# A change to a kernel

A Trainium2 kernel in raw Bass. Each change is traced through the code before it is run; then its result is given, and at the end why.

## The inputs

From the reference program:

~~~python
D_MODEL = 1024
BATCH = 1
SEQ = 1024
DEPTH = 1
DEC_BATCH = 8
DEC_SEQ = 4
PAST_LEN = 1024
PAGE_SIZE = 128
MIX_WIDTH = D_MODEL
GLA_WIDTH = MIX_WIDTH // 2
GLA_HEADS = 4
GLA_DV = GLA_WIDTH // GLA_HEADS
GLA_DK = GLA_DV // 2
GLA_KEY = GLA_HEADS * GLA_DK
GLA_GATE_RANK = 16
GLA_GATE_TAU = 16.0
GLA_CHUNK = 64
DSA_WIDTH = MIX_WIDTH - GLA_WIDTH
DSA_HEADS = 8
DSA_HEAD_DIM = DSA_WIDTH // DSA_HEADS
DSA_KV_HEADS = 2
DSA_KV_WIDTH = DSA_KV_HEADS * DSA_HEAD_DIM
IDX_HEADS = 4
IDX_DIM = 64
TOPK_MAX = 256
Q_BLOCK = 128
N_GROUPS = 4
EXPERTS_PER_GROUP = 4
N_EXPERTS = N_GROUPS * EXPERTS_PER_GROUP
TOP_K_IN_GROUP = 2
D_EXPERT = 256
EPS = 1e-6
IN_SIZES = (GLA_KEY, GLA_KEY, GLA_WIDTH, GLA_GATE_RANK, GLA_WIDTH,
            DSA_WIDTH, DSA_KV_WIDTH, DSA_KV_WIDTH, IDX_HEADS * IDX_DIM, IDX_DIM, IDX_HEADS)
IN_TOTAL = sum(IN_SIZES)
kernel_name = "hymba_gla_dsa_hmoe_adaln_step"
_gather_rows = jax.vmap(lambda a, i: a[i])
~~~

The reference program's inputs, by name, type and shape:

~~~text
x_prompt: float32 [1, 1024, 1024]
x_sample: float32 [8, 4, 1024]
cache_k: float32 [1, 80, 128, 2, 64]
cache_v: float32 [1, 80, 128, 2, 64]
cache_idx_k: float32 [1, 80, 128, 64]
state_gla: float32 [1, 8, 4, 64, 128]
page_table: int32 [8, 8]
c_prompt: float32 [1, 1024]
c_sample: float32 [8, 1024]
w_ada: float32 [1, 1024, 6144]
b_ada: float32 [1, 6144]
norm1_g: float32 [1, 1024]
w_in: float32 [1, 1024, 2644]
w_gla_gate2: float32 [1, 16, 256]
b_gla_gate: float32 [1, 256]
gla_norm_g: float32 [1, 128]
w_out: float32 [1, 1024, 1024]
norm2_g: float32 [1, 1024]
w_route_group: float32 [1, 1024, 4]
b_route_group: float32 [1, 4]
w_route_expert: float32 [1, 1024, 16]
b_route_expert: float32 [1, 16]
w_exp_gate: float32 [1, 16, 1024, 256]
w_exp_up: float32 [1, 16, 1024, 256]
w_exp_down: float32 [1, 16, 256, 1024]
final_norm_g: float32 [1024]
~~~

## The kernel

This version passes the check below. Parts that the changes do not touch are left out, as marked.

~~~python
from contextlib import ExitStack
import numpy as np
import concourse.bass as bass
from concourse import mybir
F32 = mybir.dt.float32
F16 = mybir.dt.float16
BF16 = mybir.dt.bfloat16
U16 = mybir.dt.uint16
I32 = mybir.dt.int32
ALU = mybir.AluOpType
ACT = mybir.ActivationFunctionType
AX = mybir.AxisListType
P = 128
D = 1024
KT = D // P
SEQ = 1024
NSEQ = 8
DT = 4
NS = NSEQ * DT
NT = SEQ // P
TILES = NT + 1
TOK = SEQ + NS
# ... lines 23 to 35 left out
NE, EG, DE = 16, 4, 256
BLOCKS = (2 * TOK - NE) // P + NE
SLOTS = BLOCKS * P
# ... lines 39 to 46 left out
W_SLOTS, W_SLOT = 3, 6144
def rows(i):
    return P if i < NT else NS
def cols(i):
    return slice(i * P, i * P + rows(i))
TOKEN_CHUNKS = [(0, 512), (512, 512), (1024, NS)]
def constants():
    s, t = np.arange(P)[:, None], np.arange(P)[None, :]
    n = np.arange(NS)
    same = n[:, None] // DT == n[None, :] // DT
    parts = {
# ... lines 58 to 61 left out
        "ones": np.ones((P, P)),
        "samp_rows": np.concatenate([(s == DT * (4 * half + t // 32) + t % DT) for half in range(2)], axis=1),
        "sel4": (s % NS == np.arange(NS)[None, :]),
        "samp_s_le_t": np.pad(same & (n[:, None] <= n[None, :]), ((0, P - NS), (0, 0))),
        "samp_hidden": np.pad(BIG * ~(same & (n[None, :] <= n[:, None])), ((0, P - NS), (0, 0))),
        "seq_row": np.pad(n[:, None] // DT == np.arange(NSEQ)[None, :], ((0, P - NS), (0, 0))),
        "seq_col": np.broadcast_to((n[None, :] // DT == np.arange(NSEQ)[:, None]).reshape(1, -1), (P, NSEQ * NS)),
# ... lines 69 to 74 stand in the diff
        "place_no": np.broadcast_to(np.arange(P)[None, :], (P, P)),
        "is_token": P * np.arange(TILES)[None, :] + s < TOK,
        "first": np.broadcast_to(np.arange(EG, 0, -1)[None, :], (P, EG)),
        "low_bits": np.broadcast_to([2.0 ** (LOW_BITS - 1 - i) for i in range(LOW_BITS)], (P, LOW_BITS)),
        "eps": np.full((P, 1), EPS),
        "one": np.ones((P, 1)),
    }
    place, at = {}, 0
# ... lines 83 to 85 left out
    table = np.concatenate([np.asarray(a, np.float32) for a in parts.values()], axis=1)
    bits = np.broadcast_to(np.array([1 << (30 - i) for i in range(HIGH_BITS)] + [P - 1], np.int32), (P, HIGH_BITS + 1))
    return np.ascontiguousarray(table), place, np.ascontiguousarray(bits)
def projections():
# ... lines 90 to 92 left out
    first = len(jobs)
# ... lines 94 to 102 left out
    return jobs, first, second, third
# ... lines 104 to 106 left out
        self.engine, self.sem, self.n = engine, sem, 0
    def did(self, instruction):
        instruction.then_inc(self.sem, 1)
        self.n += 1
        return self.n
    def wait(self, n=None):
        self.engine.wait_ge(self.sem, self.n if n is None else n)
def hybrid_decoder_step(nc, place, a, a_out):
    jobs, first_gla, first_gr, first_dq = projections()
    n_jobs = len(jobs)
# ... lines 117 to 123 stand in the diff
        def sem(name):
            return ctx.enter_context(nc.semaphore(name))
        def sems(name, n):
            return [sem(f"{name}{i}") for i in range(n)]
        n_const = sum(w for _, w in place.values())
        const = sb("const", [P, n_const])
        def K(name, r=P):
            at, w = place[name]
            return const[0:r, at:at + w]
        bits = sb("bits", [P, HIGH_BITS + 1], I32)
        pages = sb("pages", [1, NSEQ * PAGES], I32)
# ... lines 135 to 146 left out
        REP, HT, W, KS, G = 0, 7168, 15616, 23808, 38208
        END = G + 10944
        mem = sb("mem", [P, END])
        def at(offset, *shape, r=P):
            n = int(np.prod(shape))
            assert offset + n <= END
            v = mem[0:r, offset:offset + n]
            if len(shape) == 1:
                return v
            names = "abcd"[:len(shape)]
            return v.rearrange(f"p ({' '.join(names)}) -> p {' '.join(names)}",
                               **{names[i]: shape[i] for i in range(1, len(shape))})
# ... lines 159 to 162 left out
        h_t = at(HT, KT, TOK)
        w_dsa = at(W, KT, 580)
        x_in = [at(REP + i * D if i < 7 else W + 5120 + (i - 7) * D, D) for i in range(TILES)]
        w_slot = [at(W, KT, 512), at(W + 4096, KT, 512)]
        dkv = at(KS, TILES, 256)
        dk_t = at(KS + 2304, TOK)
        ik_t = at(KS + 3360, TOK)
        iq_t = at(KS + 4416, 2, TOK)
        ik_rows = at(KS + 6528, TILES, HD)
        glr_t = at(KS + 7104, TOK, r=16)
# ... lines 173 to 208 left out
        psum = ctx.enter_context(nc.psum_tensor("psum", [P, 8, 512], F32))
# ... lines 210 to 274 left out
        w_out = at(W, KT, D)
        gate_a = at(REP, 2, D)
        shift2 = at(REP + 2048, 2, D)
        gain2 = at(REP + 4096, 2, D)
        norm2 = at(REP + 6144, D)
        x1 = at(KS, TILES, D)
        x_again = at(G, 2, D)
        h2 = at(G + 2048, 2, D)
        h2_t = at(G + 4096, 2, KT, P)
        h2_sq = at(G + 6144, D)
        R0 = KS + TILES * D
# ... lines 286 to 301 left out
        ended = at(R0 + 1344, BLOCKS, NE)
        expert_f = at(R0 + 1856, BLOCKS)
        slot_i = sb("slot_i", [P, 2 * TILES], I32)
        expert_i = sb("expert_i", [1, BLOCKS], I32)
        w_at_i = sb("w_at_i", [1, BLOCKS], I32)
        is_new_i = sb("is_new_i", [1, BLOCKS], I32)
        slot_low = at(G + 4096, 2 * TILES, P)
        slot_block = at(G + 6400, 2 * TILES, BLOCKS)
        pair_low = at(R0 + 1888, 2 * TILES)
        pair_block = at(R0 + 1906, 2 * TILES)
        w_at_f = at(R0 + 1924, BLOCKS)
        assert R0 + 1924 + BLOCKS <= G
        low_i = sb("low_i", [P, 2 * TILES], I32)
        ids_i = sb("ids_i", [P, BLOCKS], I32)
        W_DOWN = 2 * KT * DE
        gate_up_at = lambda off: mem[:, bass.ds(off, W_DOWN)].rearrange("p (n k f) -> p n k f", n=2, k=KT)
        down_at = lambda off: mem[:, bass.ds(off + W_DOWN, 2 * D)].rearrange("p (m d) -> p m d", m=2)
        E0 = W_SLOT * W_SLOTS
        x_slot = at(E0, 2, D)
# ... lines 321 to 323 left out
        hid = at(G + 512, 2, DE)
        hid_t = at(G + 1024, 2, 2, P)
        y_rows = at(G + 1536, 2, D)
        y_a = at(0, TILES, D)
        y_b = at(TILES * D, TILES, D)
        assert 2 * TILES * D <= KS
# ... lines 330 to 336 stand in the diff
        top_t = sb("top_t", [P, 7], I32)
        top_try = sb("top_try", [P, 7], I32)
        top_keep = sb("top_keep", [P, 7], I32)
        top_keep_f = sb("top_keep_f", [P, 7])
        top_low = sb("top_low", [P, 7])
# ... lines 342 to 375 left out
        s_mix_g = sem("s_mix_g")
        s_rep2_loaded = sem("s_rep2_loaded")
        s_dq_samp = sem("s_dq_samp")
        s_slots_known = sem("s_slots_known")
        s_ids_known = sem("s_ids_known")
# ... lines 381 to 386 stand in the diff
        s_state_mid = sem("s_state_mid")
        s_o = sem("s_o")
        s_kv = sem("s_kv")
        s_mix_g_turned = sem("s_mix_g_turned")
        s_k_seq_t = sem("s_k_seq_t")
# ... lines 392 to 430 left out
        s_ys = sems("s_y_stored", 2)
# ... lines 432 to 436 left out
        s_yp = sems("s_y_of_tiles", (TILES + 1) // 2)
# ... lines 438 to 444 left out
        turns = [(k, slot, b) for k, (pair, n) in enumerate(groups) for slot in range(2) for b in range(pair[slot] + 1)]
# ... lines 446 to 461 left out
        def load_pages(engine, b, found, name, to, loaded):
            cache = a[name][0]
            for p, page in enumerate(found[b]):
                rows_of_page = cache[bass.ds(page, 1)]
                rows_of_page = rows_of_page.rearrange("a p d -> (a p) d" if len(rows_of_page.shape) == 3 else "a p n d -> (a p) (n d)")
                engine.dma_start(to[:, b % RING, p, :], rows_of_page).then_inc(loaded[b % RING], 16)
        @block.sync
        def _(sp):
# ... lines 470 to 487 left out
            def load_x(k):
                if k % 2 == 0 and k // 2 < TILES // 3:
                    for i in range(3 * (k // 2), 3 * (k // 2) + 3):
                        sp.dma_start(x_in[i][0:rows(i), :], x_dram(i)).then_inc(s_x[k // 2], 16)
# ... lines 492 to 546 left out
            for i in range(TILES):
# ... lines 548 to 551 left out
                sp.dma_start(x_again[0:rows(i), i % 2, :], x_dram(i)).then_inc(s_x[i % 2], 16)
            we = {n: a[n][0] for n in ("w_exp_gate", "w_exp_up", "w_exp_down")}
            def load_gate_up(j, e, to, needed):
                for n, name in enumerate(("w_exp_gate", "w_exp_up")):
                    sp.dma_start(gate_up_at(to)[:, n], we[name][bass.ds(e, 1)].rearrange("e (p k) f -> (e p) k f", k=KT),
                                 **needed).then_inc(s_ew[j % W_SLOTS], 16)
            def load_down(j, e, to, needed):
                sp.dma_start(down_at(to), we["w_exp_down"][bass.ds(e, 1)].rearrange("e (p c) d -> (e p) c d", c=2),
# ... lines 560 to 565 left out
            for j in range(1, BLOCKS):
                e = sp.value_load(expert_i[0:1, j:j + 1], min_val=0, max_val=NE - 1)
                to = sp.value_load(w_at_i[0:1, j:j + 1], min_val=0, max_val=W_SLOT * (W_SLOTS - 1))
                is_new = sp.value_load(is_new_i[0:1, j:j + 1], min_val=0, max_val=1)
                if j >= W_SLOTS:
                    sp.wait_ge(s_gate_up, j - W_SLOTS + 1)
                load_gate_up(j, e, to, {"cond": is_new})
# ... lines 573 to 578 stand in the diff
                sp.dma_start(y, y_b[0:rows(i), i, :]).then_inc(s_yout, 16)
            sp.wait_ge(s_yout, 16 * TILES)
        @block.gpsimd
        def _(pool):
            own = Own(pool, s_own_pool)
            def rep_rows(dst, chunk, loaded):
                c = slice(chunk * D, (chunk + 1) * D)
                pool.dma_start(dst[:, 0, :], m_dram[0:1, c].to_broadcast([P, D])).then_inc(loaded, 16)
# ... lines 587 to 597 left out
            pool.tensor_scalar(iw_sel, K("sel4"), iw_col[:, 0:1], None, ALU.mult).then_inc(s_iw_sel, 1)
# ... lines 599 to 616 left out
            own.did(pool.memset(reset16[:, SEQ:TOK:DT], 0.0))
# ... lines 618 to 620 left out
            own.did(pool.tensor_copy(score[0], K("future")))
            pool.tensor_copy(score[1][:, P:2 * P], K("future"))
# ... lines 623 to 625 left out
            for j in range(2):
                pool.tensor_tensor(q_own[:, :, j, :], gq_t[:, j, SEQ:TOK].unsqueeze(1).to_broadcast([P, NSEQ, NS]),
                                   K("seq_col").rearrange("p (b t) -> p b t", b=NSEQ), ALU.mult)
            pool.wait_ge(s_gla_k_kept, TILES)
            for b in range(NSEQ):
                last = pool.tensor_scalar(k_own[:, b, :], k_rows[0:NS, NT % 2, :, :].rearrange("p j c -> p (j c)"),
                                          K("seq_row", NS)[:, b:b + 1], None, ALU.mult)
# ... lines 633 to 647 left out
            for n in range(2):
                for g in range(GQ):
                    head = (n * GQ + g) * DT
                    last = pool.tensor_copy(dq_samp[n * HD:(n + 1) * HD, :, head:head + DT],
                                            dq_t[n * HD:(n + 1) * HD, g, SEQ:TOK].rearrange("p (b t) -> p b t", t=DT))
# ... lines 653 to 663 left out
            pool.dma_start(norm2, a["norm2_g"].to_broadcast([P, D])).then_inc(s_rep2_loaded, 16)
            for i in range(TILES):
                pool.wait_ge(s_h2, i + 1)
                pool.dma_start(h2_dram[i * P:i * P + rows(i), :], h2[0:rows(i), i % 2, :]).then_inc(s_h2d[i % 2], 16)
# ... lines 668 to 670 left out
            def gather_x(j):
                pool.indirect_dma_start(x_slot[:, j % 2, :], None, h2_dram, bass.IndirectOffsetOnAxis(ids_i[:, j:j + 1], axis=0)).then_inc(s_xs[j % 2], 16)
# ... lines 673 to 676 left out
            pool.dma_start(final_g, a["final_norm_g"].unsqueeze(0).to_broadcast([P, D])).then_inc(s_tailw, 16)
            GATHERED_BEFORE = 2
            for j in range(BLOCKS + GATHERED_BEFORE):
                if j + GATHERED_BEFORE < BLOCKS:
                    pool.wait_ge(s_x_slot_turned, j + 1)
                    gather_x(j + GATHERED_BEFORE)
# ... lines 683 to 696 stand in the diff
        def _(pe):
            ident = K("ident")
            own = Own(pe, s_own_pe)
            pe.wait_ge(s_const, 48)
            pe.wait_ge(s_csig, 1)
# ... lines 702 to 705 left out
            def ada_products(ring, n_pass, k):
# ... lines 707 to 709 left out
                for c in range(4):
                    w = ring[slot][0:P if k < KT else 1, c * ADA_C:(c + 1) * ADA_C]
                    x = c_t[:, k, :] if k < KT else K("ones", 1)[:, 0:QUAD]
                    mm = pe.matmul(psum[QUAD * c:QUAD * (c + 1), 2, :], x, w, start=(k == 0), stop=(k == KT))
                mm.then_inc(s_ada_used, 1)
            def turn_x_tile(i):
# ... lines 716 to 718 left out
                for k in range(KT):
                    t = pe.transpose(psum[:, (0 if i % 2 else 6) + k // 4, (k % 4) * rows(i):(k % 4 + 1) * rows(i)],
                                     x_in[i][0:rows(i), k * P:(k + 1) * P], ident[0:rows(i), 0:rows(i)])
# ... lines 722 to 730 left out
            def project(n):
                kind, i, c = jobs[n]
# ... lines 733 to 735 left out
                if kind in ("tm_dsa", "gv", "gr"):
                    if n == 0:
                        pe.wait_ge(s_w_dsa, 16)
                    if kind == "tm_dsa":
                        pe.wait_ge(s_h_t, 2)
                    if kind == "gv" and i == 0:
                        pe.wait_ge(s_w[1], 16)
                    if kind == "gr" and i == 0:
                        pe.wait_ge(s_w[0], W_LOADED[0])
                    parts = {"tm_dsa": [(w_dsa, 0, 256, 0), (w_dsa, C_IK - C_DKV, HD + GQ, 256)],
                             "gv": [(w_slot[1], 0, 512, 0)], "gr": [(w_slot[0], 0, 512, 0)]}[kind]
                    for w, c0, width, to in parts:
                        for k in range(KT):
                            mm = pe.matmul(bank[0:rows(i), to:to + width], h_t[:, k, cols(i)], w[:, k, c0:c0 + width],
                                           start=(k == 0), stop=(k == KT - 1))
                elif kind == "iq_samp":
                    for h in range(GQ):
                        for k in range(KT):
                            mm = pe.matmul(bank[0:HD, h * NS:(h + 1) * NS],
                                           w_dsa[:, k, C_IQ - C_DKV + h * HD:C_IQ - C_DKV + (h + 1) * HD],
                                           h_t[:, k, SEQ:TOK], start=(k == 0), stop=(k == KT - 1))
# ... lines 757 to 828 left out
            pe.matmul(psum[:, 6, 0:NS], iq_samp, ik_t[0:HD, SEQ:TOK], start=True, stop=True).then_inc(s_ixs, 1)
# ... lines 830 to 1008 left out
            for m, (k, slot, b) in enumerate(turns):
# ... lines 1010 to 1021 left out
            def out_project(i):
                r = rows(i)
# ... lines 1024 to 1030 left out
            def route(i):
                r = rows(i)
# ... lines 1033 to 1038 left out
            def logits(i):
                r = rows(i)
# ... lines 1041 to 1056 left out
            pe.matmul(psum[:, 0, 0:TILES * NE], K("s_lt_t"), flat, start=True, stop=False)
            for d in range(1, TILES):
                pe.matmul(psum[:, 0, d * NE:TILES * NE], K("ones"), flat[:, 0:(TILES - d) * NE], start=False, stop=(d == TILES - 1))
            for i in range(TILES):
                mm = pe.matmul(psum[:, 1, 0:NE], K("ones"), routed[:, i, :], start=(i == 0), stop=(i == TILES - 1))
            mm.then_inc(s_ranks, 1)
            pe.wait_ge(s_slots_marked, 1)
            for m in range(2 * TILES):
# ... lines 1065 to 1071 stand in the diff
            def turn_x(j, u, occurrence, first=False):
                pe.wait_ge(s_xs[u], 16 * (occurrence + 1))
                if not first:
                    pe.wait_ge(s_x_slot_t, j)
                for k in range(KT):
                    t = pe.transpose(psum[:, k // 4, (k % 4) * P:(k % 4 + 1) * P], x_slot[:, u, k:D:KT], ident)
# ... lines 1078 to 1110 left out
            turn_x(0, 0, 0, first=True)
            pe.wait_ge(s_experts_known, 1)
            w_at = [0] * BLOCKS
            for j in range(BLOCKS):
                w_at[j] = weights_of(j)
                gate_up(j, w_at[j])
                if j + 1 < BLOCKS:
# ... lines 1118 to 1121 left out
            down(BLOCKS - 1, w_at[BLOCKS - 1])
        @block.scalar
        def _(act):
            own = Own(act, s_own_act)
            copy = ACT.Copy
# ... lines 1127 to 1130 left out
            act.activation(norm1_t[:, :], c_turned[:, :, 1 + NSEQ], copy)
            act.wait_ge(s_ss, 1)
            act.activation(c_t[:, :, 0:1 + NSEQ], c_turned[:, :, 0:1 + NSEQ], copy).then_inc(s_ct, 1)
            def keep_ada(n_pass, m):
# ... lines 1135 to 1137 left out
                act.activation(m, psum[:, 2, :], copy).then_inc(s_ada_m, 1)
# ... lines 1139 to 1156 left out
            def keep(n):
                kind, i, c = jobs[n]
# ... lines 1159 to 1191 left out
            def keep_keys(i):
# ... lines 1193 to 1195 left out
                act.activation(ik_t[:, cols(i)], psum[:, 2 + i % 2, P:P + r], copy).then_inc(s_k_t, 1)
# ... lines 1197 to 1211 left out
            for b in range(NSEQ):
                if b >= 2:
                    act.wait_ge(s_iks_used, b - 1)
                for c in range(2):
                    act.wait_ge(s_ikp_used, 2 * b + c + 1)
                    act.activation(ik_seq_t[:, b % 2, c * 512:(c + 1) * 512], psum[0:HD, 6 + c, :], copy).then_inc(s_iks_t, 1)
            act.wait_ge(s_iks_used, NSEQ)
            act.wait_ge(s_ix_sum, n)
            act.activation(ik_cols.rearrange("p (c n) -> p c n", c=2), psum[:, 0:2, :], copy).then_inc(s_iks_t, 1)
# ... lines 1221 to 1234 left out
            act.activation(tmp_t, tmp_t, ACT.Ln, bias=K("one")).then_inc(s_gate_act, 1)
# ... lines 1236 to 1252 left out
            def rstd_gla(i):
                r = rows(i)
                own.wait(squared[i])
                act.activation(rstd_g[0:r, i, :], ss_g[0:r, i, :], ACT.Sqrt, scale=1.0 / DV, bias=K("eps", r)).then_inc(s_rstd_g, 1)
            for c in range(TILES):
# ... lines 1258 to 1261 left out
                act.activation(k_rows[0:r, c % 2, :, :], psum[0:r, 4, 0:2 * P].rearrange("p (j k) -> p j k", j=2), copy).then_inc(s_gla_k_kept, 1)
# ... lines 1263 to 1270 left out
                act.activation(gv[0:r, c, :], psum[0:r, 5 + c % 2, :], copy).then_inc(s_o_kept, 1)
# ... lines 1272 to 1278 left out
            for b in range(NSEQ):
# ... lines 1280 to 1283 left out
                act.activation(k_seq_t[:, b % SET, :].rearrange("p (c n) -> p c n", c=2), turned, copy).then_inc(s_k_seq_t, 1)
            def keep_mix_g(i):
                r = rows(i)
                act.wait_ge(s_mix_g_turned, i + 1)
                act.activation(mix_t[:, 0:4, cols(i)], psum[:, 2 + i % 2, 0:4 * r].rearrange("p (k t) -> p k t", k=4), copy).then_inc(s_mix_g_t, 1)
# ... lines 1289 to 1298 left out
            for half in range(2):
                act.wait_ge(s_p_samp_turned, half + 1)
                act.activation(p_samp_t[:, half, 0:PAGES, :].rearrange("p (c k) r -> p c (k r)", c=2), psum[:, 4 + 2 * half:6 + 2 * half, :], copy)
                act.activation(p_samp_t[0:NS, half, PAGES, :], psum[0:NS, 2 + half, 0:P], copy).then_inc(s_p_samp_t, 1)
            act.wait_ge(s_p_inv, 1)
            for half in range(2):
                act.wait_ge(s_o_samp, half + 1)
                act.activation(o_samp[:, half, :], psum[:, 4 + 2 * half, 0:P], copy, scale=p_sum[:, 2 * half:2 * half + 1]).then_inc(s_o_samp_rows, 1)
            for half in range(2):
                act.wait_ge(s_v_pages_used, half + 1)
                for n in range(2):
                    of_head = psum[n * HD:(n + 1) * HD, 5 + 2 * half, 0:P].rearrange("p (b n g t) -> p n g b t", b=SET, n=2, g=GQ)[:, n]
                    at_tokens = slice(SEQ + half * SET * DT, SEQ + (half + 1) * SET * DT)
                    for g in range(GQ):
                        kept = act.activation(mix_t[n * HD:(n + 1) * HD, 4 + g, at_tokens].rearrange("p (b t) -> p b t", t=DT), of_head[:, g], copy)
# ... lines 1314 to 1320 left out
            def keep_turned(m):
# ... lines 1322 to 1324 left out
                act.activation(prob_t[:, m % 3, :], psum[:, 4 + m % 2, :], copy).then_inc(s_turn_kept, 1)
            def keep_o(k, slot):
                (pair, n), half = groups[k], slice(groups[k][1] * HD, (groups[k][1] + 1) * HD)
                act.wait_ge(s_weighed, GROUP_BLOCKS * k + (pair[0] + 1 if slot == 0 else GROUP_BLOCKS))
                act.activation(mix_t[half, 4:8, cols(pair[slot])],
                               psum[half, 6 + slot, :].rearrange("p (g t) -> p g t", g=GQ), copy).then_inc(s_o_prompt, 1)
            KEPT_AFTER = 2
            o_after = {GROUP_BLOCKS * k + (pair[0] if slot == 0 else GROUP_BLOCKS - 1) + KEPT_AFTER: (k, slot)
                       for k, (pair, n) in enumerate(groups) for slot in range(2)}
            for u in range(PER_GROUP):
                exponent(u)
            for m, (k, slot, b) in enumerate(turns):
# ... lines 1337 to 1345 left out
            def square2(i):
                r = rows(i)
                act.wait_ge(s_x1, i + 1)
                n = own.did(act.activation(h2_sq[0:r, :], x1[0:r, i, :], ACT.Square, accum_out=ss[0:r, i:i + 1]))
                own.wait(n)
                act.activation(rstd[0:r, i:i + 1], ss[0:r, i:i + 1], ACT.Sqrt, scale=1.0 / D, bias=K("eps", r)).then_inc(s_rstd2, 1)
            def keep_h2(i):
                r = rows(i)
# ... lines 1354 to 1356 left out
                act.activation(h2_t[:, i % 2, :, 0:r].rearrange("p (c k) t -> p c k t", c=2),
                               psum[:, 4:6, 0:4 * r].rearrange("p c (k t) -> p c k t", k=4), copy).then_inc(s_h2_t, 1)
            def keep_logits(i):
                r = rows(i)
                act.wait_ge(s_logits, i + 1)
                act.activation(logit[0:r, i, :], psum[0:r, 6, 0:20], copy).then_inc(s_logits_kept, 1)
# ... lines 1363 to 1367 left out
                if 2 <= i <= TILES + 1:
                    keep_h2(i - 2)
            act.wait_ge(s_groups_centred, 1)
            act.activation(grp, grp, ACT.Exp)
            act.activation(le, le, ACT.Exp).then_inc(s_route_exp, 1)
# ... lines 1373 to 1378 stand in the diff
                if j >= 2:
                    act.wait_ge(s_gate_up, j - 1)
                act.activation(x_slot_t[:, j % 2, :, :].rearrange("p (c k) t -> p c (k t)", c=2), psum[:, 0:2, :], copy).then_inc(s_x_slot_t, 1)
            keep_x(0)
            for j in range(BLOCKS):
# ... lines 1384 to 1388 left out
                if j + 1 < BLOCKS:
# ... lines 1390 to 1393 left out
                act.activation(hid_t[:, u, :, :], psum[:, 4 + u, 0:2 * P].rearrange("p (m t) -> p m t", m=2), copy).then_inc(s_hid_t, 1)
            for i in range(TILES):
                r = rows(i)
                act.wait_ge(s_y_sum, i + 1)
                n = own.did(act.activation(y_sq[0:r, :], x1[0:r, i, :], ACT.Square, accum_out=y_ss[0:r, i:i + 1]))
                own.wait(n)
                act.activation(y_rstd[0:r, i:i + 1], y_ss[0:r, i:i + 1], ACT.Sqrt, scale=1.0 / D, bias=K("eps", r)).then_inc(s_y_rstd, 1)
        @block.vector
        def _(dve):
# ... lines 1403 to 1405 left out
            def keep_x_t(i):
                dve.wait_ge(s_x_turned, i + 1)
                bank = 0 if i % 2 else 6
                dve.tensor_copy(h_t[:, :, cols(i)].rearrange("p (c k) t -> p c k t", c=2),
                                psum[:, bank:bank + 2, 0:4 * rows(i)].rearrange("p c (k t) -> p c k t", k=4)).then_inc(s_x_t, 1)
            for i in range(TILES):
                dve.wait_ge(s_rstd, i // 3 + 1)
                x = x_in[i][0:rows(i), :]
                dve.tensor_scalar(x, x, rstd[0:rows(i), i:i + 1], None, ALU.mult).then_inc(s_x_scaled, 1)
# ... lines 1415 to 1420 left out
            for c in range(2):
                at_c = slice(4 * c, 4 * c + 4)
                own.did(dve.tensor_copy(shift1_t[:, at_c, :], m1[:, c]))
                own.did(dve.scalar_tensor_tensor(gain1_t[:, at_c, :], m1[:, 2 + c], 1.0, norm1_t[:, at_c].unsqueeze(2).to_broadcast([P, 4, 1 + NSEQ]),
                                                 ALU.add, ALU.mult))
# ... lines 1426 to 1428 left out
            for k in range(MOD_DVE):
                last = own.did(dve.tensor_scalar(h_t[:, k, 0:SEQ], h_t[:, k, 0:SEQ], gain1_t[:, k, 0:1], shift1_t[:, k, 0:1], ALU.mult, ALU.add))
            samp = h_t[:, :, SEQ:TOK].rearrange("p k (s t) -> p k s t", t=DT)
# ... lines 1432 to 1434 left out
            dve.tensor_tensor(samp, samp, of_seq(shift1_t), ALU.add).then_inc(s_h_t, 1)
            n = 0
            for job, (i, s0, width) in enumerate(INDEX_JOBS):
                to = score[i][:, s0:s0 + width]
# ... lines 1439 to 1449 left out
                if s0 + width == P * (i + 1):
                    dve.wait_ge(s_ix_sum, n)
                    dve.tensor_tensor(score[i][:, i * P:], score[i][:, i * P:], K("future"), ALU.subtract).then_inc(s_score, 1)
# ... lines 1453 to 1486 left out
            dve.tensor_tensor(score[NT][0:NS, PAST:LS], psum[0:NS, 7, 0:NS], K("samp_hidden", NS), ALU.subtract).then_inc(s_score, 1)
# ... lines 1488 to 1495 left out
            def count_halves(base, values, cuts):
                for j, (i, r, width) in enumerate(rowsets):
                    if j >= 2:
                        dve.wait_ge(s_top, base + j - 1)
                    dve.tensor_scalar(marks[0:r, j % 2, 0:width].bitcast(values[j].dtype), values[j], cuts[0:r, j:j + 1], None,
                                      ALU.is_ge, ALU.add, accum_out=top_count[0:r, j:j + 1]).then_inc(s_top, 1)
            steps = n_sets + 5
            dve.tensor_copy(top_try[:, :], top_t[:, :]).then_inc(s_top, 1)
            with dve.Fori(0, HIGH_BITS) as bit:
                dve.wait_ge(s_top, bit * steps + 1)
                dve.tensor_tensor(top_try[:, :], top_t[:, :], bits[:, bass.ds(bit, 1)].to_broadcast([P, n_sets]), ALU.bitwise_or).then_inc(s_top, 1)
# ... lines 1507 to 1535 left out
            def seek_low(first, last):
                with dve.Fori(first, last) as bit:
# ... lines 1538 to 1540 left out
                    dve.tensor_tensor(top_try_low[:, :], top_low[:, :], low_bit, ALU.add).then_inc(s_top, 1)
# ... lines 1542 to 1548 left out
                    dve.tensor_tensor(top_low[:, :], top_low[:, :], top_keep_f[:, :], ALU.add).then_inc(s_top, 1)
# ... lines 1550 to 1585 left out
            for c in range(TILES):
# ... lines 1587 to 1590 left out
                if c < NT:
                    dve.tensor_tensor(attn_g[:, c % 2, :, :], psum[:, 2 + c % 2, :].rearrange("p (h t) -> p h t", h=H_GLA),
                                      K("s_le_t").unsqueeze(1).to_broadcast([P, H_GLA, P]), ALU.mult).then_inc(s_attn_masked, 1)
# ... lines 1594 to 1597 left out
                else:
                    dve.tensor_tensor(attn_samp.rearrange("p (h t) -> p h t", h=H_GLA),
                                      psum[0:NS, 2 + c % 2, 0:H_GLA * NS].rearrange("p (h t) -> p h t", h=H_GLA),
                                      K("samp_s_le_t", NS).unsqueeze(1).to_broadcast([NS, H_GLA, NS]), ALU.mult).then_inc(s_attn_masked, 1)
# ... lines 1602 to 1604 left out
                if c < NT:
# ... lines 1606 to 1608 left out
                    dve.tensor_tensor(state, state, state_new, ALU.add).then_inc(s_state, 1)
# ... lines 1610 to 1636 left out
            for j, (i, r, width) in enumerate(rowsets):
# ... lines 1638 to 1649 left out
                dve.tensor_scalar(x, mark, -BIG, BIG, ALU.mult, ALU.add).then_inc(s_masks, 1)
# ... lines 1651 to 1694 left out
            def gate_add(i):
# ... lines 1696 to 1702 left out
                dve.tensor_tensor(x1[0:r, i, :], x1[0:r, i, :], x_again[0:r, i % 2, :], ALU.add).then_inc(s_x1, 1)
            def modulate(i):
# ... lines 1705 to 1712 left out
                dve.tensor_tensor(h2[0:r, i % 2, :], h2[0:r, i % 2, :], shift2[0:r, g, :], ALU.add).then_inc(s_h2, 1)
# ... lines 1714 to 1718 left out
            def step(instruction):
                own.did(instruction)
                own.wait()
            def over(x, *shape):
                for _ in range(len(shape) + 1 - len(x.shape)):
                    x = x.unsqueeze(len(x.shape))
                return x.to_broadcast([P, *shape])
            def first_largest(x, to):
                step(dve.tensor_reduce(col9[:, 0, :], x, AX.X, ALU.max))
                step(dve.tensor_tensor(to, x, over(col9[:, 0, :], TILES, EG), ALU.is_equal))
                step(dve.tensor_tensor(to, to, K("first").unsqueeze(1).to_broadcast([P, TILES, EG]), ALU.mult))
                step(dve.tensor_reduce(col9[:, 0, :], to, AX.X, ALU.max))
                step(dve.tensor_tensor(to, to, over(col9[:, 0, :], TILES, EG), ALU.is_equal))
            dve.wait_ge(s_logits_kept, TILES)
            dve.wait_ge(s_w_route_loaded, 64)
            step(dve.tensor_tensor(logit, logit, b_route.unsqueeze(1).to_broadcast([P, TILES, 20]), ALU.add))
            step(dve.tensor_reduce(col9[:, 1, :], logit[:, :, 0:EG], AX.X, ALU.max))
            step(dve.tensor_tensor(grp, logit[:, :, 0:EG], over(col9[:, 1, :], TILES, EG), ALU.subtract))
            first_largest(grp, g_hot)
            step(dve.tensor_tensor(pick.rearrange("p i (g e) -> p i g e", g=N_GROUPS), logit[:, :, N_GROUPS:].rearrange("p i (g e) -> p i g e", g=N_GROUPS),
                                   over(g_hot, TILES, N_GROUPS, EG), ALU.mult))
            step(dve.tensor_reduce(le, pick.rearrange("p i (g e) -> p i e g", g=N_GROUPS), AX.X, ALU.add))
            step(dve.tensor_reduce(col9[:, 1, :], le, AX.X, ALU.max))
            dve.tensor_tensor(le, le, over(col9[:, 1, :], TILES, EG), ALU.subtract).then_inc(s_groups_centred, 1)
            dve.wait_ge(s_route_exp, 1)
            step(dve.tensor_reduce(col9[:, 1, :], grp, AX.X, ALU.add))
            first_largest(le, e_hot[:, 0])
            step(dve.scalar_tensor_tensor(pick[:, :, 0:EG], e_hot[:, 0], -2.0, le, ALU.mult, ALU.add))
            first_largest(pick[:, :, 0:EG], e_hot[:, 1])
            step(dve.tensor_tensor(pick[:, :, 0:EG], e_hot[:, 1], le, ALU.mult))
            step(dve.tensor_reduce(col9[:, 2, :], pick[:, :, 0:EG], AX.X, ALU.add))
            step(dve.scalar_tensor_tensor(col9[:, 3, :], col9[:, 2, :], 1.0, col9[:, 1, :], ALU.add, ALU.mult))
            step(dve.reciprocal(w_pair[:, 0, :], col9[:, 3, :]))
            step(dve.tensor_tensor(w_pair[:, 1, :], w_pair[:, 0, :], col9[:, 2, :], ALU.mult))
            for n in range(2):
                step(dve.tensor_tensor(hot[:, n].rearrange("p i (g e) -> p i g e", g=N_GROUPS), over(g_hot, TILES, N_GROUPS, EG),
                                       e_hot[:, n].unsqueeze(2).to_broadcast([P, TILES, N_GROUPS, EG]), ALU.mult))
            step(dve.tensor_tensor(routed, hot[:, 0], hot[:, 1], ALU.add))
            dve.tensor_tensor(routed, routed, over(K("is_token"), TILES, NE), ALU.mult).then_inc(s_routed, 1)
            dve.wait_ge(s_ranks, 1)
            step(dve.tensor_copy(count_e, psum[:, 1, 0:NE]))
            step(dve.tensor_tensor(n_full, over(count_e, NE, TILES), K("full_before").unsqueeze(1).to_broadcast([P, NE, TILES]), ALU.is_gt))
            step(dve.tensor_reduce(blocks_of, n_full, AX.X, ALU.add))
            step(dve.tensor_tensor_scan(blocks_end, K("ones")[:, 0:NE], blocks_of, 0.0, ALU.mult, ALU.add))
            step(dve.tensor_tensor(blocks_of, blocks_end, blocks_of, ALU.subtract))
            step(dve.tensor_scalar(blocks_of, blocks_of, float(P), None, ALU.mult))
            step(dve.tensor_tensor(slot_f, psum[:, 0, 0:TILES * NE].rearrange("p (i e) -> p i e", e=NE), blocks_of.unsqueeze(1).to_broadcast([P, TILES, NE]), ALU.add))
            for n in range(2):
                step(dve.tensor_tensor(pick, hot[:, n], slot_f, ALU.mult))
                step(dve.tensor_reduce(slot_pair[:, n, :], pick, AX.X, ALU.add))
            dve.tensor_copy(slot_i[:, :], slot_pair.rearrange("p n i -> p (n i)")).then_inc(s_slots_known, 1)
            dve.wait_ge(s_slots_known, 1)
            step(dve.tensor_tensor(low_i[:, :], slot_i[:, :], bits[:, HIGH_BITS:HIGH_BITS + 1].to_broadcast([P, 2 * TILES]), ALU.bitwise_and))
# ... lines 1772 to 1774 left out
            for m in range(2 * TILES):
                own.did(dve.tensor_scalar(slot_low[:, m, :], K("place_no"), pair_low[:, m:m + 1], None, ALU.is_equal))
            own.wait()
            step(dve.tensor_tensor(slot_block, K("block_no").unsqueeze(1).to_broadcast([P, 2 * TILES, BLOCKS]),
                                   over(pair_block, 2 * TILES, BLOCKS), ALU.is_equal))
            per_pair = lambda x: x.rearrange("p (n i) j -> p n i j", n=2)
            of_token = lambda name: K(name).unsqueeze(1).unsqueeze(3).to_broadcast([P, 2, TILES, BLOCKS])
            dve.tensor_tensor(per_pair(slot_token), per_pair(slot_block), of_token("token_no"), ALU.mult).then_inc(s_slots_marked, 1)
            step(dve.tensor_tensor(ended, over(K("block_no"), BLOCKS, NE), blocks_end.unsqueeze(1).to_broadcast([P, BLOCKS, NE]), ALU.is_ge))
            step(dve.tensor_reduce(expert_f, ended, AX.X, ALU.add))
            step(dve.tensor_scalar(expert_f, expert_f, float(NE - 1), None, ALU.min))
            own.did(dve.tensor_copy(expert_i[:, :], expert_f[0:1, :]))
            own.did(dve.memset(is_new_i[:, 0:1], 0))
            own.did(dve.tensor_tensor(is_new_i[:, 1:], expert_f[0:1, 1:], expert_f[0:1, 0:BLOCKS - 1], ALU.subtract))
# ... lines 1789 to 1794 stand in the diff
            def keep_y(j):
                u = j % 2
                dve.wait_ge(s_down, j + 1)
                if j >= 2:
# ... lines 1799 to 1804 stand in the diff
                                                          halves_of(gate_m[:, 0, :]), ALU.mult, ALU.mult)))
                dve.scalar_tensor_tensor(halves_of(y_rows[:, u, :]), psum[:, 6:8, :], weight_of[:, 1, j:j + 1],
                                         halves_of(y_rows[:, u, :]), ALU.mult, ALU.add).then_inc(s_y_rows, 1)
            for j in range(BLOCKS):
                u = j % 2
                dve.wait_ge(s_silu_g, j + 1)
                if j >= 2:
                    dve.wait_ge(s_hid_turned, j - 1)
                dve.tensor_tensor(hid[:, u, :], psum[:, 2 + u, DE:2 * DE], silu_g[:, u, :], ALU.mult).then_inc(s_hid, 1)
                if j >= 1:
                    keep_y(j - 1)
            keep_y(BLOCKS - 1)
# ... lines 1817 to 1828 stand in the diff
                if i + 1 < TILES:
                    add_pair(i + 1)
                r = rows(i)
                dve.wait_ge(s_y_rstd, i + 1)
                own.wait(own.did(dve.reciprocal(y_rstd[0:r, i:i + 1], y_rstd[0:r, i:i + 1])))
                dve.scalar_tensor_tensor(y_b[0:r, i, :], x1[0:r, i, :], y_rstd[0:r, i:i + 1], final_g[0:r, :],
# ... lines 1835 to 1839 left out
OUTPUTS = {
    "y_prompt": (1, SEQ, D), "y_sample": (NSEQ, DT, D),
# ... lines 1842 to 1846 left out
def kernel(**inputs):
# ... lines 1848 to 1851 left out
    arrays = {f"in_{n}": np.ascontiguousarray(inputs[n]) for n in INPUTS}
    arrays["in_const"], arrays["in_bits"] = table, bits
    a = {n[3:]: nc.dram_tensor(n, x.shape, mybir.dt.from_np(x.dtype), kind="ExternalInput").ap() for n, x in arrays.items()}
    out = {n: nc.dram_tensor(f"out_{n}", shape, F32, kind="ExternalOutput").ap() for n, shape in OUTPUTS.items()}
# ... lines 1856 to 1858 left out
~~~

## The check

Each version is built for the chip and then run in the instruction-level simulator with its race detector on. The run must end, and the outputs must be finite and agree with the reference within bounds. A version can fail by a data race, a semaphore race, a deadlock, NaN or inf, wrong values, a read of memory that it has not written, or a refusal by the build. The simulator fills memory that was never written with NaN and refuses most reads of bytes that still belong to an earlier tile.

## Change 1, to the kernel above

~~~diff
--- before.py
+++ after.py
@@ -69,6 +69,9 @@
         "full_before": np.broadcast_to((P * np.arange(TILES) - (np.arange(TILES) == 0))[None, :], (P, TILES)),
         "slot_step": np.broadcast_to(W_SLOT * np.append(np.diff(np.arange(NE) % W_SLOTS), 0)[None, :], (P, NE)),
         "block_no": np.broadcast_to(np.arange(BLOCKS)[None, :], (P, BLOCKS)),
+        "row_no": np.concatenate([(1 + (n * TILES + np.arange(TILES)[None, :]) * P + s) * (P * np.arange(TILES)[None, :] + s < TOK)
+                                  for n in range(2)], axis=1),
+        "spare_row": 1 + 2 * TILES * P + s,
         "token_no": (P * np.arange(TILES)[None, :] + s) * (P * np.arange(TILES)[None, :] + s < TOK),
         "is_prompt": np.broadcast_to(np.arange(TILES)[None, :] < NT, (P, TILES)),
         "is_samp": (np.arange(TILES)[None, :] == NT) & (s < NS),
@@ -117,7 +120,7 @@
     job_of = {j: n for n, j in enumerate(jobs)}
     m_dram = nc.dram_tensor("adaln_rows", (1 + NSEQ, 6 * D), F32, kind="Internal").ap()
     h2_dram = nc.dram_tensor("h2_rows", (TOK, D), F32, kind="Internal").ap()
-    y_of_slot = nc.dram_tensor("y_of_slot", (SLOTS, D), F32, kind="Internal").ap()
+    y_of_token = nc.dram_tensor("y_of_token", (2 * TILES * P + P, D), F32, kind="Internal").ap()
     with ExitStack() as ctx:
         def sb(name, shape, dt=F32):
             return ctx.enter_context(nc.sbuf_tensor(name, shape, dt))
@@ -330,7 +333,11 @@
         slot_token = at(G + 6976, 2 * TILES, BLOCKS)
         slot_prompt = at(G + 7680, 2 * TILES, BLOCKS)
         slot_samp = at(G + 8256, 2 * TILES, BLOCKS)
+        slot_row = at(G + 8832, 2 * TILES, BLOCKS)
         weight_of = at(G + 10752, 2, BLOCKS)
+        row_of = at(G + 10848, BLOCKS)
+        row_spare = at(G + 10880, BLOCKS)
+        row_i = at(G + 10912, BLOCKS).bitcast(I32)
         gate_m = at(G + 7680, 2, D)
         final_g = at(G + 9728, D)
         y_sq = at(G + 3584, D)
@@ -381,6 +388,8 @@
         s_x_slot_turned = sem("s_x_slot_turned")
         s_y_rows = sem("s_y_rows")
         s_y_sum = sem("s_y_sum")
+        s_y_half = sem("s_y_half_sum")
+        s_rows_known = sem("s_rows_known")
         s_attn_masked = sem("s_attn_masked")
         s_attn = sem("s_attn")
         s_gla_k_turned = sem("s_gla_k_turned")
@@ -573,6 +582,12 @@
                 if j >= W_SLOTS:
                     sp.wait_ge(s_down, j - W_SLOTS + 1)
                 load_down(j, e, to, {"cond": is_new})
+            for u in range(2):
+                sp.wait_ge(s_ys[u], 16 * (BLOCKS // 2))
+            for i in range(TILES):
+                for n, y in enumerate((y_a, y_b)):
+                    first = (n * TILES + i) * P
+                    sp.dma_start(y[0:rows(i), i, :], y_of_token[first:first + rows(i), :]).then_inc(s_yp[(i + 1) // 2], 16)
             for i in range(TILES):
                 sp.wait_ge(s_y_ready, i + 1)
                 y = rows_of(a_out["y_sample"]) if i == NT else a_out["y_prompt"][0, i * P:(i + 1) * P, :]
@@ -683,14 +698,19 @@
                 if j >= GATHERED_BEFORE:
                     stored = j - GATHERED_BEFORE
                     pool.wait_ge(s_y_rows, stored + 1)
-                    pool.dma_start(y_of_slot[stored * P:(stored + 1) * P, :], y_rows[:, stored % 2, :]).then_inc(s_ys[stored % 2], 16)
-            pool.wait_ge(s_ys[0], 16 * (BLOCKS // 2))
-            pool.wait_ge(s_ys[1], 16 * (BLOCKS // 2))
+                    if stored == 0:
+                        pool.wait_ge(s_rows_known, 1)
+                    else:
+                        pool.wait_ge(s_ys[(stored - 1) % 2], 16 * ((stored + 1) // 2))
+                    pool.indirect_dma_start(y_of_token, bass.IndirectOffsetOnAxis(row_i[:, stored:stored + 1], axis=0),
+                                            y_rows[:, stored % 2, :], None).then_inc(s_ys[stored % 2], 16)
             for i in range(TILES):
                 r = rows(i)
-                for n, y in enumerate((y_a, y_b)):
-                    at_pair = slot_i[0:r, n * TILES + i:n * TILES + i + 1]
-                    pool.indirect_dma_start(y[0:r, i, :], None, y_of_slot, bass.IndirectOffsetOnAxis(at_pair, axis=0)).then_inc(s_yp[(i + 1) // 2], 16)
+                pool.wait_ge(s_yp[(i + 1) // 2], 64 if i else 32)
+                if i == NT:
+                    pool.tensor_tensor(y_a[0:r, i, :], y_a[0:r, i, :], y_b[0:r, i, :], ALU.add).then_inc(s_y_half, 1)
+                else:
+                    pool.tensor_tensor(x1[0:r, i, :], x1[0:r, i, :], y_a[0:r, i, :], ALU.add).then_inc(s_y_half, 1)
             pool.wait_ge(s_out_a, 16 * 6)
             pool.wait_ge(s_states_out, 64)
         @block.tensor
@@ -1065,7 +1085,7 @@
                 mm = pe.matmul(psum[:, 2, 0:BLOCKS], slot_low[:, m, :], slot_token[:, m, :], start=(m == 0), stop=(m == 2 * TILES - 1))
             mm.then_inc(s_ids_turned, 1)
             pe.wait_ge(s_slots_marked, 2)
-            for of_slot, to in ((slot_prompt, 3), (slot_samp, 4)):
+            for of_slot, to in ((slot_prompt, 3), (slot_samp, 4), (slot_row, 5)):
                 for m in range(2 * TILES):
                     mm = pe.matmul(psum[:, to, 0:BLOCKS], slot_low[:, m, :], of_slot[:, m, :], start=(m == 0), stop=(m == 2 * TILES - 1))
             mm.then_inc(s_ids_turned, 1)
@@ -1373,6 +1393,7 @@
             act.wait_ge(s_ids_turned, 1)
             act.activation(ids_i[:, :], psum[:, 2, 0:BLOCKS], copy).then_inc(s_ids_known, 1)
             act.wait_ge(s_ids_turned, 2)
+            act.activation(row_of, psum[:, 5, 0:BLOCKS], copy)
             act.activation(weight_of, psum[:, 3:5, 0:BLOCKS], copy).then_inc(s_ids_known, 1)
             def keep_x(j):
                 act.wait_ge(s_x_slot_turned, j + 1)
@@ -1789,6 +1810,7 @@
             step(dve.tensor_tensor(ended, ended, K("slot_step").unsqueeze(1).to_broadcast([P, BLOCKS, NE]), ALU.mult))
             step(dve.tensor_reduce(w_at_f, ended, AX.X, ALU.add))
             dve.tensor_copy(w_at_i[:, :], w_at_f[0:1, :]).then_inc(s_experts_known, 1)
+            step(dve.tensor_tensor(slot_row, slot_block, over(K("row_no"), 2 * TILES, BLOCKS), ALU.mult))
             step(dve.tensor_tensor(slot_block, slot_block, over(w_pair.rearrange("p n i -> p (n i)"), 2 * TILES, BLOCKS), ALU.mult))
             step(dve.tensor_tensor(per_pair(slot_prompt), per_pair(slot_block), of_token("is_prompt"), ALU.mult))
             dve.tensor_tensor(per_pair(slot_samp), per_pair(slot_block), of_token("is_samp"), ALU.mult).then_inc(s_slots_marked, 1)
@@ -1799,6 +1821,9 @@
                     dve.wait_ge(s_ys[u], 16 * (j // 2))
                 if j == 0:
                     dve.wait_ge(s_ids_known, 2)
+                    step(dve.tensor_scalar(row_spare, row_of, 0.0, K("spare_row"), ALU.is_equal, ALU.mult))
+                    step(dve.tensor_tensor(row_of, row_of, row_spare, ALU.add))
+                    dve.tensor_scalar(row_i, row_of, -1.0, None, ALU.add).then_inc(s_rows_known, 1)
                     dve.wait_ge(s_tailw, 16 * 6)
                 halves_of = lambda x: x.rearrange("p (c d) -> p c d", c=2)
                 own.wait(own.did(dve.scalar_tensor_tensor(halves_of(y_rows[:, u, :]), psum[:, 6:8, :], weight_of[:, 0, j:j + 1],
@@ -1817,12 +1842,11 @@
             def add_pair(i):
                 r = rows(i)
                 dve.wait_ge(s_yp[(i + 1) // 2], 64 if i else 32)
-                y = y_a[0:r, i, :]
+                dve.wait_ge(s_y_half, i + 1)
+                y = y_b[0:r, i, :]
                 if i == NT:
-                    own.wait(own.did(dve.tensor_tensor(y, y, y_b[0:r, i, :], ALU.add)))
+                    y = y_a[0:r, i, :]
                     own.wait(own.did(dve.tensor_tensor(y, y, gate_m[0:r, 1, :], ALU.mult)))
-                else:
-                    own.wait(own.did(dve.tensor_tensor(x1[0:r, i, :], x1[0:r, i, :], y_b[0:r, i, :], ALU.add)))
                 dve.tensor_tensor(x1[0:r, i, :], x1[0:r, i, :], y, ALU.add).then_inc(s_y_sum, 1)
             add_pair(0)
             for i in range(TILES):
~~~

### Trace

1. The hunks in order.
   - Constants: `row_no` [P,18] and `spare_row` [P,1].
   - DRAM: `y_of_slot` becomes `y_of_token`, 2*9*128+128 = 2432 rows.
   - SBUF views: `slot_row` G+8832, `row_of` G+10848, `row_spare` G+10880, `row_i` G+10912 as int32.
   - Semaphores: `s_y_half`, `s_rows_known`.
   - SP: waits both `s_ys`, then issues 18 plain loads incrementing `s_yp`.
   - Pool: plain stores become scatters with a wait on the previous scatter. The gathers of y become adds incrementing `s_y_half`.
   - PE: a third product into PSUM bank 5.
   - ACT: copies bank 5 to `row_of`.
   - DVE: computes `slot_row`, then `row_i` inside `keep_y(0)`. `add_pair` loses the adds moved to Pool.

2. Sizes. TOK = 1056, BLOCKS = 2096//128 + 16 = 32, TILES = 9. `slot_row` takes 576 words, G+8832 to G+9408. `weight_of` ends at G+10816; `row_of` is 10848..10880, `row_spare` 10880..10912, `row_i` 10912..10944, which is exactly END, so the assert in `at` holds. `mem` does not grow; `const` grows by 19 words (76 bytes). The SBUF total cannot be formed from the printed lines.

3. Does `slot_row` collide with `gate_m` (G+7680..9728)? The overlap is with `gate_m[:, 1]`, 8704..9728. `slot_samp` (8256..8832) already reaches into both halves, so that load has to follow PE's second group. Its wait is in left-out lines. The second `s_ids_turned` increment now sits on the last matmul of the loop that includes `slot_row`, and ACT's second `s_ids_known` follows both copies, so either signal covers the new reader. Earlier tenants of G+8832 and G+10848 are not all printed; the printed h2-phase views end at G+7168.

4. Values. `over(K("row_no"), 18, 32)` unsqueezes once and broadcasts to [P,18,32]. `slot_block` is read by a `step`, which waits for completion, before the next `step` overwrites it with weights. The following `s_slots_marked` increment therefore publishes `slot_row` too. Padding tokens may name a slot that a real pair uses, but `row_no` is 0 for them. Each used slot receives one value, 1..2304, and unused slots receive 0. The fp32 one-hot sum is exact at this size.

5. PSUM bank 5. Its last earlier user in the printed lines is `keep_h2`, reading banks 4:6 in one instruction; bank 4 was already written by this loop, so bank 5 has the same ordering through `s_logits_kept` and the routing chain. Later, bank 5 takes the hid transpose of block 1 (`psum[:, 4 + u, ...]`). That needs `s_hid`, hence DVE, hence `s_silu_g`, issued by ACT after the `row_of` copy. Is the copy without its own increment covered? The ScalarE queue is strict FIFO in the Trainium skill's PSUM page, and the next activation carries `s_ids_known`; the same shape stands in the `p_samp_t` copies.

6. `row_i`. DVE waits `s_ids_known` 2. Then `(row_of == 0) * spare_row` is formed, added in a completed `step`, and -1.0 is added with int32 output. Used slots give 0..2303, unused ones 2304+s, at most 2431, inside 2432 rows. The scalars are an immediate and a [P,1] pointer, all operands start at partition 0 in SBUF, and integers convert exactly. The view is a 4-byte bitcast, as legal an operand as an int32 tensor.

7. Duplicate indices in one scatter? Used rows are distinct, and spare rows differ by partition. The Trainium skill's DMA page demands uniqueness within one indirect scatter, and this satisfies it. Across scatters, spare rows repeat, so order is needed. stored=0 waits `s_rows_known`. stored=1: `s_ys[0]` >= 16. stored=2: `s_ys[1]` >= 16*(3//2) = 16. stored=3: `s_ys[0]` >= 32. stored=31: `s_ys[0]` >= 256. Each value is the full count of all scatters so far on that semaphore, so every scatter follows its predecessor's completion.

8. Deadlock? Pool at j=2 waits `s_x_slot_turned` 3, gathers block 4, waits `s_y_rows` 1 and then `s_rows_known` 1. DVE raises `s_rows_known` in `keep_y(0)` before its `s_y_rows` increment. Waits on earlier scatters need only DMAs already issued. DVE's `s_ys[u]` wait of 16*(j//2) in `keep_y(2)` needs scatter 0, which depends on nothing later. No cycle arises.

9. SP loads. The removed Pool waits on `s_ys` reappear on SP: both at 16*16 = 256, all 32 scatters. Each load reads rows `(n*9+i)*128` on, for `rows(i)` rows; every real pair has a slot, so all of them were written. Rows 32..127 of tile 8 are never read. Destinations `y_a` 0..9216 and `y_b` 9216..18432 overlay the weight slots. Scatter completion implies `s_y_rows` 32, hence `s_down` 32, hence PE has finished with the weights. `x_slot` starts at 18432, outside.

10. `s_yp` counts. Tile 0 puts 2*16 = 32 on sem 0; tiles 1,2 put 64 on sem 1; tiles 7,8 put 64 on sem 4. Both Pool and DVE wait for 32 or 64, the full value, so no partial count can satisfy them.

11. Pool adds. Both operands are SBUF fp32, legal for GpSimd. `x1` was last written by DVE's `gate_add` and read by ACT's square and `modulate`; the path through `s_rstd2`, DVE, `s_y_rows`, scatter, `s_ys`, SP load and `s_yp` orders all of those before Pool. Tile i then goes to DVE on `s_y_half` i+1, which Pool alone increments.

12. Arithmetic. Prompt: Pool gives x1+y_a, DVE adds y_b. Tile 8: Pool gives y_a+y_b in `y_a`, DVE multiplies by `gate_m[:, 1]` with a wait, then adds to x1. This equals the former sum. The final write over `y_b[i]` waits `s_y_rstd` i+1, reached from ACT only after `s_y_sum` i+1, so the earlier reads of `y_b` by DVE, or by Pool on tile 8, have completed.

13. SP stores wait `s_y_ready`, and the loads ahead of them depend only on scatters, so SP does not block a producer. The `indirect_dma_start` argument order (out, out_offset, in_, in_offset) matches the given scatter call. Two more semaphores are added; the total cannot be counted here.

14. Weighing: no fault appears. The riskiest access is the repeated spare rows across scatters, closed by `pool.wait_ge(s_ys[(stored - 1) % 2], 16 * ((stored + 1) // 2))`. Residual doubt lies in hidden tenants of the new G offsets and the hidden wait before `gate_m`. The forecast is a pass.

Verdict before the run: it passes the check (chance of passing: 86 in 100).

### Result

The version passed the check. It also gave the right result on a Trainium2 chip.

## Why change 1 passed

A near version failed with a data race:

~~~text
RaceCondition: Single-core race (core 0)
WRITE(y_of_token) without proper synchronization with prior op WRITE(y_of_token) that updates s_y_stored1 to 48, but this WRITE only waited on s_y_stored1 >= 32. Both are SDMA packets (numbered per (queue, engine) ring, over the whole run, in the order their producers registered them): prior is packet #116 on SWDGE queue 0 (qPoolDynamic) engine 14; current is packet #118 on SWDGE queue 0 (qPoolDynamic) engine 14: same ring (engine 14), but no packet from #116 up to (not including) #118 carries DMB or WB, and a bit on the later packet itself orders nothing before it. Remedy: DMB or WB on the ea [cut]
[cut]
~~~

From that version to this one:

~~~diff
--- before.py
+++ after.py
@@ -701,4 +701,6 @@
                     if stored == 0:
                         pool.wait_ge(s_rows_known, 1)
+                    else:
+                        pool.wait_ge(s_ys[(stored - 1) % 2], 16 * ((stored + 1) // 2))
                     pool.indirect_dma_start(y_of_token, bass.IndirectOffsetOnAxis(row_i[:, stored:stored + 1], axis=0),
                                             y_rows[:, stored % 2, :], None).then_inc(s_ys[stored % 2], 16)
~~~

The weakest place is the scatter into `y_of_token`. Block slots with no pair get row 2304+s, so different scatters can name the same spare row. The added line `pool.wait_ge(s_ys[(stored - 1) % 2], 16 * ((stored + 1) // 2))` makes each scatter start only after its predecessor's full count.

The near version lacks it. There Pool learned of earlier stores through `s_y_rows`, since DVE's `keep_y` waits `s_ys[u]` at `16 * (j // 2)`. For scatter 6, `keep_y(5)` gives `s_ys[1]` >= 32 and `keep_y(6)` gives `s_ys[0]` >= 48. Scatter 5 raises `s_ys[1]` to 48. This matches the message: prior updates `s_y_stored1` to 48, waited only >= 32. The pair is likely scatters 5 and 6; the message names neither. With the line, scatter 6 waits for 16 * (7 // 2) = 48.

The rule comes from the message and from the Trainium skill's DMA page: two DMAs on one queue and engine that write the same bytes are not ordered by it, and the ordering a kernel author has is the completion semaphore. The loads never read rows from 2304 up, so an overlap confined to spare rows would leave the outputs unchanged; the near version on a chip is not run.

The trace in hindsight. The forecast was right. Step 7 decided it: its thresholds recount correctly (16, 16, 32, then 256 for `stored` = 31), and it names the exact hazard that the near version hit. Step 4's "Each used slot receives one value, 1..2304" holds only as a loose bound: the largest unmasked entry is 1 + 17*128 + 31 = 2208. Step 6's "Used slots give 0..2303" is loose likewise: the rows lie in 0..2207. Both bounds stay below the spare rows, so the looseness changes nothing. Step 3 left earlier tenants and the wait before the `gate_m` load to left-out lines, and step 13 left the semaphore total open. The pass shows no fault there in the simulator, and the separate chip run gave the right result.

To carry over. When plain stores to disjoint rows become scatters that may repeat a filler row across DMAs, check that each scatter waits for the full completion count of the one before, on the other parity's semaphore too; a buffer-reuse wait does not cover the scatter just before.
